# A change to a kernel

A Trainium2 kernel in raw Bass. Each change is traced through the code before it is run; then its result is given, and at the end why.

## The inputs

From the reference program:

~~~python
D_MODEL = 1024
BATCH = 1
SEQ = 256
DEPTH = 2
GRID_W = 64
CTX_LEN = 256
N_EVEN = (DEPTH + 1) // 2
N_ODD = DEPTH // 2
EPS = 1e-6
ROPE_HEAD_DIM = 64
ROPE_FREQS = ROPE_HEAD_DIM // 4
ROPE_BASE = 10000.0
SC_WIDTH = D_MODEL // 2
DA_HEADS = 4
DA_HEAD_DIM = ROPE_HEAD_DIM
DA_V_DIM = 2 * DA_HEAD_DIM
DA_QK_WIDTH = DA_HEADS * 2 * DA_HEAD_DIM
DA_WIDTH = DA_HEADS * DA_V_DIM
Q_BLOCK = 128
EVEN_SPLITS = (SC_WIDTH, 2 * SC_WIDTH, 3 * SC_WIDTH, 3 * SC_WIDTH + DA_QK_WIDTH, 3 * SC_WIDTH + 2 * DA_QK_WIDTH)
EVEN_IN = 3 * SC_WIDTH + 2 * DA_QK_WIDTH + DA_WIDTH
EVEN_OUT = SC_WIDTH + DA_WIDTH
POOL_WINDOWS = (2, 4, 8, 16)
POOL_RADII = tuple(w // 2 for w in POOL_WINDOWS)
POOL_GROUPS = 4
POOL_WIDTH = D_MODEL // 2
POOL_GROUP_DIM = POOL_WIDTH // POOL_GROUPS
RET_HEADS = 4
RET_QK_DIM = ROPE_HEAD_DIM
RET_V_DIM = 2 * RET_QK_DIM
RET_QK_WIDTH = RET_HEADS * RET_QK_DIM
RET_WIDTH = RET_HEADS * RET_V_DIM
RET_CHUNK = 128
ODD_OUT = POOL_WIDTH + RET_WIDTH
TOP_K = 4
def setup_inputs(seed=0):
    out = dict(first_inputs(seed))
    for name, value in second_inputs(seed + 1).items():
        if name != "x":
            out[name + "_2"] = value
    return out
def setup_inputs(seed=0):
    import zlib
    import numpy as np
    out = dict(_drawn_inputs(seed))
    spreads = {}
    factors = {'da_q_norm': 5.52,
     'da_k_norm': 4.811,
     'da_lq1': 7.666,
     'da_lk1': 8.0,
     'da_lq2': 6.449,
     'da_lk2': 8.0,
     'da_subln_g': 2.728,
     'pool_scale': 3.641,
     'ret_gn_g': 6.269,
     'ffn_conv_b': 8.0,
     'g_post_mix_2': 2.937,
     'attn_norm_w_2': 2.945,
     'hgrn_lb_2': 3.703,
     'hgrn_norm_w_2': 6.402,
     'g_post_ffn_2': 4.393,
     'b_router_2': 4.231,
     'b_gu_2': 8.0,
     'b_down_2': 8.0}
    for name, (base, spread) in spreads.items():
        noise = np.random.default_rng([zlib.crc32(name.encode()), seed]).standard_normal(out[name].shape)
        drawn = base * np.exp(spread * noise) if base else spread * noise
        out[name] = __import__('jax').numpy.asarray(drawn.astype(out[name].dtype))
    for name, factor in factors.items():
        out[name] = (out[name] * factor).astype(out[name].dtype)
    return out
~~~

## The kernel

This version passes the check below. Parts that the changes do not touch are left out, as marked.

~~~python
from contextlib import ExitStack
import numpy as np
import concourse.bass as bass
from concourse import mybir
ALU = mybir.AluOpType
ACT = mybir.ActivationFunctionType
AX = mybir.AxisListType
F32 = mybir.dt.float32
I32 = mybir.dt.int32
P = 128
D = 1024
DC = D // P
S = 256
T2 = 512
# ... lines 15 to 18 left out
NE = 32
CAP = 64
MAXB = S * 4 // CAP + NE
RING = 12
NARROW = 7
# ... lines 24 to 33 left out
TAB = [("ones", 256), ("eps", 1), ("ident", 128), ("bd64", 128), ("rot", 128), ("cos", 256), ("sin", 256),
# ... lines 35 to 37 left out
def offsets(spec):
    at, out = 0, {}
    for name, n in spec:
        out[name] = (at, n)
        at += n
    return out, at
VOFF, NV = offsets(VEC)
TOFF, NT = offsets(TAB)
VLATE, TLATE = VOFF["mod_b1"][0], TOFF["tri"][0]
def tables():
    t = {}
    p = np.arange(P)
    t["ident"] = np.eye(P)
# ... lines 51 to 82 left out
def program(nc, xin, vec, tab, late, brouter, mod_w, ev_w_in, ev_w_out, od_w_in, od_w_out, pool_w,
            ffn_w_up, ffn_w_down, w_ada, w_in2, w_out2, w_router, w_gu, w_down, out):
    with ExitStack() as ctx:
        def sb(name, shape, dt=F32):
            return ctx.enter_context(nc.sbuf_tensor(name, shape, dt))
        def sem(name):
            return ctx.enter_context(nc.semaphore(name))
# ... lines 90 to 106 left out
        bank = [ctx.enter_context(nc.psum_tensor(f"bank{i}", [P, 512], F32)) for i in range(8)]
        def V(name, a=0, b=None):
            at, n = VOFF[name]
            return vecs[:, at + a:at + (n if b is None else b)]
        def V1(name, i=0):
            return V(name, i, i + 1)
        def C(name, a=0, b=None):
            at, n = TOFF[name]
            return tabs[:, at + a:at + (n if b is None else b)]
        ident, ones, bd64, rotm = C("ident"), C("ones", 0, P), C("bd64"), C("rot")
# ... lines 117 to 134 left out
        def G(name):
            if name not in names:
                names[name] = sem(name)
            return names[name]
# ... lines 139 to 151 left out
        def full(eng, key):
            b, n = turn[key]
            eng.wait_ge(bank_full[b], n + 1)
            return bank[b]
# ... lines 156 to 210 left out
        XG = big[:, 5, :]
# ... lines 212 to 218 left out
        AV = big[:, 9, :]
        AC = big[:, 10, :]
# ... lines 221 to 224 left out
        OH = big[:, 23, 4 * CAP:6 * CAP].rearrange("p (l s) -> p l s", l=2)
        BG = tmp[:, 1, :]
# ... lines 227 to 257 left out
        def pair_banks(i, half):
            return [bank[4 * (i % 2) + x][:, 0:half] for x in range(4)]
        PAIR_SLOT = {}
# ... lines 261 to 264 left out
        ACC = [at_half[6:8], at_half[3:5], at_half[5:7], at_half[7:8], at_half[8:9], at_half[9:10],
# ... lines 266 to 277 left out
        def _(pe):
            pending = [0]
            def mm(o, l, r, start, stop, inc=None):
                ins = pe.matmul(o, l, r, start=start, stop=stop, skip_group_check=True)
                if inc is not None:
                    ins.then_inc(inc, 1)
# ... lines 284 to 287 left out
            def claim(key, b=None):
# ... lines 289 to 295 left out
                return bank[b], bank_full[b]
# ... lines 297 to 324 left out
            def modulation(m, part):
                w = (mod_w[0], mod_w[1], w_ada[0])[m].rearrange("(p t) n -> p t n", t=8)
                bk, fl = claim(("mr", m, part), 7)
                for s in range(4):
                    ws = slot((w[:, 2 * s:2 * s + 2, D * part:D * part + D], 2048)).rearrange("p (k n) -> p k n", k=2)
                    for k in range(2):
                        t = 2 * s + k
                        for g in range(4):
                            mm(bk[32 * g:32 * g + 32, 0:256], cs[:, t, :], ws[:, k, 256 * g:256 * g + 256],
                               t == 0, t == 7, fl if t == 7 and g == 3 else None)
                    done()
            def reduce(m, part):
                i = SUMMED.index((m, part))
                ws = ACC[i]
# ... lines 339 to 342 left out
                for x, acc in enumerate(ws):
                    last = x == len(ws) - 1
# ... lines 345 to 348 left out
            def turn_rows(m, part):
                freed(pe, ("mr", m, part))
                bk, fl = claim(("mod", m, part), 6 if m == 0 or (m == 1 and part % 2 == 0) else 7)
                for i in range(2):
                    ins = pe.transpose(bk[:, P * i:P * i + P], rows[:, part % 2, P * i:P * i + P], ident)
                ins.then_inc(fl, 1)
            def project(keys, src, n, T, wait=True, first=0, tok0=0):
                ws = slot(src).rearrange("p (k n) -> p k n", k=8)
                for cc, key in enumerate(keys):
                    bk, fl = claim(key)
                    for k in range(DC):
                        if wait:
                            hwait(n, k)
                        mm(bk[:, 0:T], ws[:, k, P * cc:P * cc + P], hT[:, k, tok0:tok0 + T],
                           k == 0, k == DC - 1, fl if k == DC - 1 else None)
                done()
            def project_rows(tag, w, c0, n, tiles, cols=range(2)):
                for s in cols:
                    ws = slot(colsrc(w, c0 + 256 * s)).rearrange("p (k n) -> p k n", k=8)
                    for tt in tiles:
                        bk, fl = claim((tag, s, tt))
                        for k in range(DC):
                            hwait(n, k)
                            mm(bk[:, 0:256], hT[:, k, P * tt:P * tt + P], ws[:, k, :],
                               k == 0, k == DC - 1, fl if k == DC - 1 else None)
                    done()
            def contract(tag, w, srcs, T, waits, behind=None, between=None):
                ng = (len(srcs) + 7) // 8
                for pair in range(4):
                    b2 = [claim((tag, 2 * pair + cc)) for cc in range(2)]
                    for g in range(ng):
                        k0, k1 = 8 * g, min(8 * g + 8, len(srcs))
                        ws = slot(colsrc(w, 256 * pair, 256, k0, k1)).rearrange("p (k n) -> p k n", n=256)
                        for cc in range(2):
                            for k in range(k0, k1):
# ... lines 384 to 386 left out
                                mm(b2[cc][0][:, 0:T], ws[:, k - k0, P * cc:P * cc + P], srcs[k],
# ... lines 388 to 393 left out
            def ffn_seven(l, T):
# ... lines 395 to 400 left out
                def weights(ws, kh, nh):
                    return [ws[:, 4 * kh + k, P * nh:P * nh + P] for k in range(4)]
# ... lines 403 to 448 left out
                PAIR_SLOT["down", l] = len(places)
# ... lines 450 to 522 left out
            def turn_p(u):
# ... lines 524 to 527 left out
                for i in range(nk):
                    ins = pe.transpose(bk[:, P * i:P * i + P], tmp[:, 2 * (u % 2), P * i:P * i + P], ident)
# ... lines 530 to 538 left out
            def fill(u, held):
                ws = held.rearrange("p (k n) -> p k n", k=8)
                if u < 4:
                    bk, fl = claim(("v0", 1, u))
                    for k in range(DC):
                        mm(bk[:, 0:256], hT[:, k, P * u:P * u + P], ws[:, k, :], k == 0, k == DC - 1,
                           fl if k == DC - 1 else None)
                else:
                    part, j = FILL[u]
                    bk, fl = claim(("g", part, j))
                    for k in range(DC):
                        mm(bk[:, :], ws[:, k, P * (j % 2):P * (j % 2) + P], hT[:, k, :], k == 0, k == DC - 1,
# ... lines 551 to 617 left out
            ws = slot((pool_w[0].rearrange("g c d -> c g d"), 512))
            for g in range(4):
                pe.wait_ge(G("pooled"), g + 1)
                bk, fl = claim(("pw", g))
                mm(bk[:, 0:S], ws[:, P * g:P * g + P], RCAT[g], True, True, fl)
# ... lines 623 to 651 left out
            def a_turn(pair):
                for u in pair:
                    pe.wait_ge(G("a_p"), u + 1)
                    bk, fl = claim(("apt", u), 6 + u % 2)
                    for i in range(4):
                        ins = pe.transpose(bk[:, P * i:P * i + P], tmp[:, u % 4, P * i:P * i + P], ident)
                    ins.then_inc(fl, 1)
            def a_pv(pair):
# ... lines 660 to 663 left out
                for i in range(len(hs)):
                    for kt in range(qt + 1):
                        for u, (bk, fl) in zip(pair, bks):
                            h = A2[u][1][i]
                            q0 = 64 * (h % 2)
                            at = P * (i * (qt + 1) + kt)
                            last = i == len(hs) - 1 and kt == qt
                            mm(bk[q0:q0 + 64, P * i:P * i + P], VA[kt][:, 64 * h:64 * h + 64],
                               tmp[:, 4 + u % 2, at:at + P], i == 0 and kt == 0, last, fl if last else None)
            def hgrn_turn(h):
                pe.wait_ge(G("g_ready"), h + 1)
                bk, fl = claim(("kdt", h), 7)
                for tt in range(2):
                    ins = pe.transpose(bk[:, P * tt:P * tt + P], KD[h][:, P * tt:P * tt + P], ident)
# ... lines 678 to 738 left out
            for i in range(4):
                for q in range(4):
                    ins = mm(bk[NE * q:NE * q + NE, P * i:P * i + P], V("bgu")[:, 4 * q + i::16], ident, i == 0, i == 3)
            ins.then_inc(fl, 1)
            bk, fl = claim("bd")
            for i in range(2):
                for r in range(4):
                    ins = mm(bk[NE * r:NE * r + NE, P * i:P * i + P], V("bdn")[:, 2 * r + i::8], ident, i == 0, i == 1)
# ... lines 747 to 752 left out
                hwait(5, k)
                mm(bk[NE * s:NE * s + NE, 0:S], wr[:, k, :], hT[:, k, 0:S], k < 4, k >= 4, fl if k == DC - 1 else None)
            freed(pe, "lp")
            for tt in range(2):
                bk, fl = claim(("lg", tt))
                mm(bk[:, 0:NE], LP[:, P * tt:P * tt + P], C("fold4"), True, False)
                mm(bk[:, 0:NE], ones[0:1, :], brow[0:1, :], False, True, fl)
            def turn_h2(tt):
                for g in range(2):
                    bk, fl = claim(("h2", tt, g), 6 + g)
                    for i in range(4):
                        ins = pe.transpose(bk[:, P * i:P * i + P], hT[:, 4 * g + i, P * tt:P * tt + P], ident)
                    ins.then_inc(fl, 1)
            turn_h2(0)
            turn_rows(2, 5)
            pe.wait_ge(G("mask"), 2)
            for tt in range(2):
                bk, fl = claim(("rank", tt))
                mm(bk[:, 0:NE], C("tri"), msk[:, tt, :], True, tt == 0, fl if tt == 0 else None)
                if tt:
                    mm(bk[:, 0:NE], ones, msk[:, 0, :], False, True, fl)
            bk, fl = claim("count")
            for tt in range(2):
                mm(bk[:, 0:NE], ones, msk[:, tt, :], tt == 0, tt == 1, fl if tt else None)
            turn_h2(1)
            pe.wait_ge(G("diag"), 1)
            bk, fl = claim("tab")
            mm(bk[:, 0:2 * (MAXB + 1)], ones, diag, True, True, fl)
            pe.wait_ge(G("gates"), 1)
            bk, fl = claim("gt")
            for tt in range(2):
                for r in range(4):
                    ins = mm(bk[NE * r:NE * r + NE, P * tt:P * tt + P], gate[:, tt, :], ident, tt == 0, tt == 1)
            ins.then_inc(fl, 1)
            base = len(stream)
            MOE["slot0"] = base
            for s in range(RING):
                place()
            def wslot(s, e):
                i, uses, last = places[base + s]
                pe.wait_ge(w_full[i], e * 16 + 16 * (uses + 1))
                return wring[:, i, :]
            def xmm(o, l, r, start, stop, inc=None):
                ins = pe.matmul(o, l, r, start=start, stop=stop, skip_group_check=True)
                if inc is not None:
                    ins.then_inc(inc, 1)
            def halves(bk, i):
                return bk[CAP * i:CAP * i + CAP, :]
            def kchunk(x, k):
                at = P * (k % 4) + CAP * (k // 4)
                return x[:, at:at + CAP]
            def gather(sels, inc):
                pe.wait_ge(G("m_sel"), sels)
                for tt in range(2):
                    for i in range(2):
                        last = tt == 1 and i == 1
                        xmm(halves(bank[7], i), SEL[:, tt, :], H2[:, tt, T2 * i:T2 * i + T2], tt == 0, tt == 1,
                            G("m_rows") if last else inc if (tt == 0 and i == 0) else None)
            def flip(dst, src, n, inc):
# ... lines 812 to 822 stand in the diff
                    xmm(bank[7][0:1, 0:CAP], IDS[:, tt:tt + 1], SEL[:, tt, :], tt == 0, tt == 1,
                        G("m_rows") if tt else inc)
# ... lines 825 to 831 stand in the diff
                    for q in range(4):
                        inc = None
                        if t == 7 and q % 2:
                            inc = G("m_glu") if q == 1 else G("m_lin")
                        elif t < 7 and q == 3:
# ... lines 837 to 845 stand in the diff
                        for i in range(2):
# ... lines 847 to 854 stand in the diff
                            YK[CAP * i:CAP * i + CAP, P * c4:P * c4 + P], SGT[CAP * i:CAP * i + CAP, :],
                            False, False, inc if c == 7 else None)
            for b in range(4, 8):
                pe.wait_ge(bank_free[b], turns[b])
            freed(pe, "bg")
            pe.wait_ge(G("tables"), 2)
            gather(1, None)
            nblk = pe.value_load(itab[0:1, 2, MAXB:MAXB + 1], min_val=NE, max_val=MAXB - 1)
# ... lines 863 to 872 stand in the diff
            accs = [claim(("acc", r), r)[0] for r in range(4)]
            for i in range(2):
                for r in range(4):
# ... lines 876 to 908 stand in the diff
            pe.wait_ge(G("m_sgt"), nblk)
            pe.wait_ge(G("m_yk"), nblk)
            scatter(G("moe_done"))
            pe.wait_ge(G("m_lin_in"), nblk)
            for n, c in enumerate((0, 1, 2, 3, 6, 7, 4, 5)):
                if c < 6:
                    pe.wait_ge(G("fin_sq_act"), c + 1)
                else:
                    pe.wait_ge(G("fin_sq_dve"), 1)
                mm(bank[4][:, 0:S], ones, hT[:, c, 0:S], n == 0, n == DC - 1, G("fin_stat") if n == DC - 1 else None)
        @block.scalar
        def _(act):
            chain = [0]
            def link(ins):
                chain[0] += 1
                ins.then_inc(G("act_chain"), 1)
                act.wait_ge(G("act_chain"), chain[0])
            def A(o, i, f, **kw):
                return act.activation(o, i, f, **kw)
            def rstd(key, o, n, width):
                bk = full(act, key)
                r = A(o, bk[:, 0:width], ACT.Ln, scale=1.0 / n, bias=C("eps"))
                release(r, key)
                freed(act, key)
                return A(o, o, ACT.Exp, scale=-0.5)
            def logs():
                act.preload_act_table_set("natural_log_exp_and_others")
            def norm_root(n, ready):
                m, part, T = NORM[n]
                if n in (0, 2, 4):
                    logs()
                for c in range(DC):
                    ready(c)
                    A(hT[:, c, 0:T], xT[:, c, 0:T], ACT.Square).then_inc(G("x_squared"), 1)
                rstd(("stat", n), tmp[:, 0, 0:T], D, T).then_inc(G("rstd"), 1)
            def norm_affine(n):
                m, part, T = NORM[n]
                act.wait_ge(G("gsc"), n + 1)
                for c in range(DC):
                    act.wait_ge(G("x_scaled"), DC * n + c + 1)
                    for hf in range(T // S):
                        ins = A(hT[:, c, S * hf:S * hf + S], hT[:, c, S * hf:S * hf + S], ACT.Identity,
                                scale=gsc[:, n, c, hf:hf + 1], bias=modv[:, m, 8 * part + c, hf:hf + 1])
                    ins.then_inc(G("h_ready"), 1)
                if n in IN_NORM:
                    take_rows(*IN_NORM[n])
            def norm(n, ready):
                norm_root(n, ready)
                if n == 1:
                    take_rows(0, 5)
                norm_affine(n)
            def ffn_seven(l, T):
                half = T // 2
                for i in range(NPAIR + 1):
                    if i < NPAIR:
                        act.wait_ge(G(f"st_prod{l}"), PRODUCTS[i, "first"])
                        if i >= 2:
                            act.wait_ge(G(f"st_c22{l}"), i - 1)
                        A(PART[i % 2][0][:, 0:half], pair_banks(i, half)[0], ACT.Copy).then_inc(G(f"st_p1{l}"), 1)
                    jj = (i - 1) // 2
                    if i % 2:
                        act.wait_ge(G(f"st_out{l}"), i)
                        act.wait_ge(G(f"st_c11{l}"), i)
                        for c in range(2):
# ... lines 973 to 975 left out
                            A(tmp[:, j % 4, 0:T], COUT[0][:, c, 0:T], ACT.Identity, scale=V1(f"fcw_{l}", FC + j),
                              bias=V1(f"fcb_{l}", j)).then_inc(G(f"ffn_mid{l}"), 1)
                    if i < NPAIR:
# ... lines 979 to 984 left out
                        A(COUT[i % 2][:, 0, 0:half], pair_banks(i, half)[0], ACT.Copy).then_inc(G(f"st_c11{l}"), 1)
# ... lines 986 to 990 left out
            def take_rows(m, part):
# ... lines 992 to 995 left out
                release(A(rows[:, part % 2, :], bk[:, 0:256], ACT.Copy), ("mr", m, part))
# ... lines 997 to 1016 left out
            for c in range(8):
# ... lines 1018 to 1020 left out
                A(big[:, c, :], bk[:, :], ACT.Copy)
# ... lines 1022 to 1027 left out
            def take_v(s, tt):
                bk = full(act, ("v0", s, tt))
                release(A(Vt(tt)[:, 256 * s:256 * s + 256], bk[:, 0:256], ACT.Copy), ("v0", s, tt))
# ... lines 1031 to 1034 left out
            def exps(u):
# ... lines 1036 to 1040 left out
                for m in range(2):
                    bk = full(act, ("s", u, m))
                    release(A(tmp[:, 2 * (u % 2) + m, 0:w], bk[:, 0:w], ACT.Exp, scale=0.125,
                              bias=sm[:, 8 + 8 * (u % 2) + m:9 + 8 * (u % 2) + m],
                              accum_out=sm[:, 10 + 8 * (u % 2) + m:11 + 8 * (u % 2) + m]), ("s", u, m))
            def copy_pt(u):
# ... lines 1047 to 1051 left out
                release(A(tmp[:, 4 + u % 2, 0:w], bk[:, 0:w], ACT.Copy), ("pt", u))
            def copy_o(u):
                h, qt = UNITS[u]
                bk = full(act, ("o", u))
                release(A(Oh(h)[:, P * qt:P * qt + P], bk[:, 0:P], ACT.Copy), ("o", u))
            def copy_c(j):
                bk = full(act, ("g", 1, j))
                release(A(big[:, 20 + j, :], bk[:, :], ACT.Copy), ("g", 1, j))
# ... lines 1060 to 1084 left out
            link(A(sm[:, 24:32], sm[:, 24:32], ACT.Copy, scale=-1.0))
# ... lines 1086 to 1093 left out
            for i in range(2):
                bk = full(act, ("rk", i))
                release(A(RK[i], bk[:, :], ACT.Copy), ("rk", i))
            decay(1)
            for i in range(2):
                bk = full(act, ("rq", i))
                release(A(RQ[i], bk[:, 0:S], ACT.Copy, scale=0.125), ("rq", i))
            decay(2)
            for s in range(2):
                for tt in range(4):
                    bk = full(act, ("v1", s, tt))
                    release(A(RV[tt][:, 256 * s:256 * s + 256], bk[:, 0:256], ACT.Copy), ("v1", s, tt))
# ... lines 1106 to 1110 left out
            for g in range(4):
                bk = full(act, ("rp", g))
                release(A(RCAT[g], bk[:, 0:S], ACT.Copy), ("rp", g))
            for h in range(4):
                bk = full(act, ("ro", h))
                A(RO[h], bk[:, 0:S], ACT.Copy)
# ... lines 1117 to 1136 left out
            def take_projection(key, dst):
                bk = full(act, key)
                release(A(dst, bk[:, 0:S], ACT.Copy), key)
# ... lines 1140 to 1156 left out
            def a_exp(u):
# ... lines 1158 to 1161 left out
                for i in range(len(hs)):
                    ins = A(tmp[:, u % 4, w * i:w * i + w], tmp[:, u % 4, w * i:w * i + w], ACT.Exp,
                            bias=st[:, i:i + 1], accum_out=st[:, 4 + i:5 + i])
                ins.then_inc(G("a_exp"), 1)
            def a_copy(u):
# ... lines 1167 to 1169 left out
                release(A(tmp[:, 4 + u % 2, :], bk[:, :], ACT.Copy), ("apt", u))
            def a_take(u):
# ... lines 1172 to 1175 left out
                A(a2_heads(OA_ALL, u), o, ACT.Copy)
                release(A(a2_heads(hT[:, :, S:T2], u), o, ACT.Square), ("ao", u))
            def copy_kdt(h):
# ... lines 1179 to 1181 left out
                release(A(KDT[h % 2], bk[:, 0:S], ACT.Copy), ("kdt", h))
            def take_or(h):
                bk = full(act, ("or", h))
                A(OR[h], bk[:, 0:S], ACT.Copy)
# ... lines 1186 to 1194 left out
            take_rows2("ir", IR, 0)
            a_take(0)
            a_take(1)
            a_exp(4)
            a_exp(5)
            take_rows2("ir", IR, 1)
            a_copy(2)
            a_copy(3)
            copy_kdt(0)
            a_take(2)
            a_take(3)
            copy_kdt(1)
            a_copy(4)
            a_copy(5)
            take_or(0)
            a_take(4)
            a_take(5)
            copy_kdt(2)
            take_or(1)
            copy_kdt(3)
            for c in range(4):
                rstd(("as2", c), tmp[:, 4 + c // 2, S * (c % 2):S * (c % 2) + S], 64, S).then_inc(G("as_rstd"), 1)
            take_or(2)
            take_or(3)
            for h in range(4):
                rstd(("or2", h), tmp[:, h // 2, S * (h % 2):S * (h % 2) + S], P, S).then_inc(G("or_rstd"), 1)
            act.wait_ge(G("pgain"), 1)
            for c in range(DC):
                bk = full(act, ("wo2", c))
                A(Y2[c], bk[:, 0:S], ACT.Copy, scale=pgain[:, c:c + 1])
                release(A(hT[:, c, 0:S], bk[:, 0:S], ACT.Square), ("wo2", c))
            rstd("post", tmp[:, 0, 0:S], D, S).then_inc(G("post_rstd"), 1)
            take_rows(2, 5)
            bk = full(act, "bg")
            release(A(BG, bk[:, :], ACT.Copy), "bg")
            bk = full(act, "bd")
            release(A(BD, bk[:, 0:S], ACT.Copy), "bd")
            norm(5, lambda c: act.wait_ge(G("x_mixed"), c + 1))
            bk = full(act, "lp")
            release(A(LP, bk[:, 0:S], ACT.Copy), "lp")
            def take_h2(tt):
                for g in range(2):
                    bk = full(act, ("h2", tt, g))
                    release(A(H2[:, tt, T2 * g:T2 * g + T2], bk[:, :], ACT.Copy), ("h2", tt, g))
            take_h2(0)
            for tt in range(2):
                act.wait_ge(G("neg_top"), tt + 1)
                A(rt[:, 32 * tt:32 * tt + 32], lg[:, tt, :], ACT.Exp, bias=sm[:, 104 + tt:105 + tt]).then_inc(G("gate_exp"), 1)
            take_h2(1)
            bk = full(act, "gt")
            release(A(GT, bk[:, 0:S], ACT.Copy), "gt")
            def take_rows_x(n):
                act.wait_ge(G("m_rows"), n)
                A(XS, bank[7][:, :], ACT.Copy).then_inc(G("m_rows_out"), 1)
            def take_columns(n):
                act.wait_ge(G("m_xn"), n - 2)
                act.wait_ge(G("m_lin"), n - 1)
                A(XG, XN, ACT.Copy).then_inc(G("m_xg"), 1)
            def sig(n):
# ... lines 1254 to 1261 stand in the diff
            act.wait_ge(G("tables"), 2)
            nblk = act.value_load(itab[0:1, 2, MAXB:MAXB + 1], min_val=NE, max_val=MAXB - 1)
            take_rows_x(1)
            sig(1)
            take_rows_x(2)
            take_act(1)
            with act.Fori(1, nblk) as b:
                take_g(b)
                sig(b + 1)
                take_columns(b + 2)
                take_act(b + 1)
            take_g(nblk)
            logs()
            act.wait_ge(G("moe_done"), 1)
            for c in range(6):
                A(hT[:, c, 0:S], bank[c // 2][:, S * (c % 2):S * (c % 2) + S], ACT.Square).then_inc(G("fin_sq_act"), 1)
            act.wait_ge(G("fin_stat"), 1)
            link(A(tmp[:, 0, 0:S], bank[4][:, 0:S], ACT.Ln, scale=1.0 / D, bias=C("eps")))
            A(tmp[:, 0, 0:S], tmp[:, 0, 0:S], ACT.Exp, scale=-0.5).then_inc(G("fin_rstd"), 1)
        @block.vector
        def _(dve):
            chain = [0]
            v = dve
            def link(ins):
                chain[0] += 1
                ins.then_inc(G("dve_chain"), 1)
                dve.wait_ge(G("dve_chain"), chain[0])
            def TT(o, a, b, op):
                return v.tensor_tensor(o, a, b, op)
            def TS(o, a, s1, s2, op0, op1=None):
                return v.tensor_scalar(o, a, s1, s2, op0, op1) if op1 is not None else v.tensor_scalar(o, a, s1, None, op0)
            def STT(o, a, s1, b, op0, op1):
                return v.scalar_tensor_tensor(o, a, s1, b, op0, op1)
            MUL, ADD, SUB = ALU.mult, ALU.add, ALU.subtract
            def modulation(m, part):
                w = 2 if m < 2 else 1
                key = ("mod", m, part)
                bk = full(dve, key)
                mv = modv[:, m, 8 * part:8 * part + 8, :].rearrange("p (g i) w -> p g i w", i=2)
                bs = V(f"mod_b{m}", 8 * part, 8 * part + 8).rearrange("p (g i) -> p g i", i=2)
                tr = bk[:, 0:256].rearrange("p (i g w) -> p g i w", i=2, g=4)
                for x in range(w):
                    ins = TT(mv[:, :, :, x], tr[:, :, :, 2 if m == 2 else x], bs, ADD)
                release(ins, key)
                if part % 3 == 1:
                    freed(dve, key)
                    gain = (("n1_0", "n2_0"), ("n1_1", "n2_1"), ("gpm", "gpf"))[m][part // 3]
                    STT(gsc[:, 2 * m + part // 3, :, 0:w], modv[:, m, 8 * part:8 * part + 8, 0:w], 1.0,
                        V(gain).unsqueeze(2).to_broadcast([P, DC, w]), ADD, MUL).then_inc(G("gsc"), 1)
            def norm(n):
                T = NORM[n][2]
                dve.wait_ge(G("rstd"), n + 1)
                for c in range(DC):
                    TT(hT[:, c, 0:T], xT[:, c, 0:T], tmp[:, 0, 0:T], MUL).then_inc(G("x_scaled"), 1)
            def residual(tag, m, part, T):
                for c in range(DC):
                    bk = full(dve, (tag, c))
                    for hf in range(T // S):
                        ins = STT(xT[:, c, S * hf:S * hf + S], bk[:, S * hf:S * hf + S],
                                  modv[:, m, 8 * part + c, hf:hf + 1], xT[:, c, S * hf:S * hf + S], MUL, ADD)
# ... lines 1322 to 1337 left out
            def residual_pair(tag, m, part, pair, T):
                for c in (2 * pair, 2 * pair + 1):
                    bk = full(dve, (tag, c))
                    for hf in range(T // S):
                        ins = STT(xT[:, c, S * hf:S * hf + S], bk[:, S * hf:S * hf + S],
                                  modv[:, m, 8 * part + c, hf:hf + 1], xT[:, c, S * hf:S * hf + S], MUL, ADD)
                    release(ins, (tag, c))
            def weight_sums(l, i):
                at, uses, last = places[PAIR_SLOT[l, i]]
                ws = wring[:, at, :].rearrange("p (k n) -> p k n", k=8)
                b11, b12, b21, b22 = ws[:, 0:4, 0:P], ws[:, 0:4, P:], ws[:, 4:8, 0:P], ws[:, 4:8, P:]
                t1, t2, t3, t4 = (WSUM[i % 2][:, t] for t in range(4))
                dve.wait_ge(w_full[at], 16 * (uses + 1))
# ... lines 1351 to 1483 left out
            def att_p(u):
# ... lines 1485 to 1487 left out
                e0, e1 = tmp[:, 2 * (u % 2), 0:w], tmp[:, 2 * (u % 2) + 1, 0:w]
# ... lines 1489 to 1491 left out
                link(TS(e1, e1, sm[:, o + 5:o + 6], sm[:, 4:5], MUL, MUL))
                STT(e0, e0, sm[:, o + 4:o + 5], e1, MUL, SUB).then_inc(G("att_p"), 1)
# ... lines 1494 to 1706 left out
                bk = full(dve, ("rank", tt))
                release(STT(posn[:, tt, :], bk[:, 0:NE], 1000.0, msk[:, tt, :], ADD, MUL), ("rank", tt))
                freed(dve, ("rank", tt))
                TS(posn[:, tt, :], posn[:, tt, :], -1000.0, None, ADD)
            nb = lr[:, 0, :]
            bk = full(dve, "count")
            link(TS(nb, bk[:, 0:NE], float(CAP), 1.0, ALU.is_gt, ADD))
            for i in range(2, 4):
                ins = STT(nb, bk[:, 0:NE], float(CAP * i), nb, ALU.is_gt, ADD)
                if i == 2:
                    link(ins)
            release(ins, "count")
            freed(dve, "count")
            link(v.tensor_tensor_scan(cum, C("ones", 0, NE), nb, 0.0, MUL, ADD))
            minus_p = C("rbase", 0, 1)
            link(TS(le, cum, minus_p, 0.0, ADD, ALU.is_le))
            link(TT(le2, le, cum, MUL))
            v.tensor_reduce(col[:, 0:1], le, AX.X, ADD)
            link(v.tensor_reduce(col[:, 1:2], le2, AX.X, ALU.max))
            TS(col[:, 0:1], col[:, 0:1], float(NE - 1), None, ALU.min)
            link(TS(col[:, 2:3], col[:, 1:2], minus_p, -float(CAP), ADD, MUL))
            TS(diag[:, 0:MAXB + 1], C("ident", 0, MAXB + 1), col[:, 0:1], None, MUL)
            link(TS(diag[:, MAXB + 1:], C("ident", 0, MAXB + 1), col[:, 2:3], None, MUL))
            TS(sm[:, 126:127], sm[:, 32:33], 1.0, None, MUL).then_inc(G("diag"), 1)
            for tt in range(2):
                TS(IDS[:, tt:tt + 1], minus_p, -1.0, float(P * tt), MUL, ADD)
            TS(itab[:, 1, 0:NE], cum, -1.0, None, ADD)
            link(v.tensor_copy(itab[:, 2, MAXB:MAXB + 1], cum[:, NE - 1:NE]))
            TS(sm[:, 123:124], sm[:, 32:33], 1.0, None, MUL).then_inc(G("tables"), 1)
            for tt in range(2):
                dve.wait_ge(G("gate_exp"), tt + 1)
                link(v.tensor_tensor_reduce(out=gate[:, tt, :], in0=rt[:, 32 * tt:32 * tt + 32], in1=msk[:, tt, :],
                                            scale=1.0, scalar=0.0, op0=MUL, op1=ADD,
                                            accum_out=sm[:, 106 + tt:107 + tt]))
                link(v.reciprocal(sm[:, 108 + tt:109 + tt], sm[:, 106 + tt:107 + tt]))
                link(TS(gate[:, tt, :], gate[:, tt, :], sm[:, 108 + tt:109 + tt], None, MUL))
            TS(sm[:, 125:126], sm[:, 32:33], 1.0, None, MUL).then_inc(G("gates"), 1)
            bk = full(dve, "tab")
            v.tensor_copy(itab[:, 0, :], bk[:, 0:MAXB + 1])
            release(v.tensor_copy(offt, bk[:, MAXB + 1:2 * (MAXB + 1)]), "tab")
            freed(dve, "tab")
            TS(sm[:, 124:125], sm[:, 32:33], 1.0, None, MUL).then_inc(G("tables"), 1)
            def select(e, b):
                for tt in range(2):
                    ins = TS(SEL[:, tt, :], C("iota", 0, CAP), offt[:, bass.ds(b, 1)], posn[:, tt, bass.ds(e, 1)], ADD,
                             ALU.is_equal)
                ins.then_inc(G("m_sel"), 1)
            def one_hot(e):
                one = C("fold").rearrange("p (l e) -> p l e", l=2)[:, :, bass.ds(e, 1)]
                v.tensor_copy(OH, one.to_broadcast([P, 2, CAP])).then_inc(G("m_oh"), 1)
            def gselect(e, b, n):
                for tt in range(2):
                    ins = TS(SGS[:, tt, :], C("iota"), offt[:, bass.ds(b, 1)], posn[:, tt, bass.ds(e, 1)], ADD,
                             ALU.is_equal)
                ins.then_inc(G("m_gs_raw"), 1)
                dve.wait_ge(G("m_gs_raw"), n)
                for tt in range(2):
                    ins = TS(SGS[:, tt, :], SGS[:, tt, :], gate[:, tt, bass.ds(e, 1)], None, MUL)
                ins.then_inc(G("m_gs"), 1)
# ... lines 1766 to 1774 stand in the diff
                dve.wait_ge(G("m_lin_in"), n)
                STT(LI, LI, 1.0, GL, ADD, MUL).then_inc(G("m_prod"), 1)
                dve.wait_ge(G("m_prod"), n)
                dve.wait_ge(G("m_sig"), n)
                TT(AV, LI, SI, MUL).then_inc(G("m_act"), 1)
            def take_ids(n, held):
                dve.wait_ge(G("m_rows"), n + 1)
                if held is not None:
                    dve.wait_ge(G("m_xn"), held)
                v.tensor_copy(ITOK[0:1, :], bank[7][0:1, 0:CAP]).then_inc(G("m_tok"), 1)
            def take_y(n):
                dve.wait_ge(G("m_y"), n)
                v.tensor_copy(YK, bank[6][:, :]).then_inc(G("m_yk"), 1)
            dve.wait_ge(G("tables"), 2)
            nblk = dve.value_load(itab[0:1, 2, MAXB:MAXB + 1], min_val=NE, max_val=MAXB - 1)
            one_hot(0)
            select(0, 0)
            e1 = dve.value_load(itab[0:1, 0, 1:2], min_val=0, max_val=NE - 1)
# ... lines 1793 to 1800 stand in the diff
            take_x(2)
            take_ids(2, None)
            with dve.Fori(1, nblk) as b:
                ep = dve.value_load(itab[0:1, 0, bass.ds(b - 1, 1)], min_val=0, max_val=NE - 1)
                en = dve.value_load(itab[0:1, 0, bass.ds(b + 1, 1)], min_val=0, max_val=NE - 1)
                es = dve.value_load(itab[0:1, 0, bass.ds(b + 2, 1)], min_val=0, max_val=NE - 1)
                take_y(b)
# ... lines 1808 to 1816 stand in the diff
            gselect(el, nblk - 1, nblk)
            take_y(nblk)
            dve.wait_ge(G("moe_done"), 1)
            link(v.tensor_copy(big[:, 19, :], bank[3][:, :]))
            y = big[:, 19, :].rearrange("p (c s) -> p c s", s=S)
            TT(hT[:, 6:8, 0:S], y, y, MUL).then_inc(G("fin_sq_dve"), 1)
            dve.wait_ge(G("fin_rstd"), 1)
            for c in range(DC):
                ins = STT(YF[c], bank[c // 2][:, S * (c % 2):S * (c % 2) + S], fgain[:, c:c + 1], tmp[:, 0, 0:S], MUL, MUL)
                if c < DC - 1:
                    ins.then_inc(G("y_final"), 1)
                else:
                    link(ins)
                    TT(xT[:, c, 0:S], xT[:, c, 0:S], YF[c], ADD).then_inc(G("x_last"), 1)
        @block.gpsimd
        def _(pool):
            source = hT.rearrange("p (i c) t -> p i c t", i=2)
            target = XN.rearrange("p (c i s) -> p i c s", c=4, i=2)
            pool.wait_ge(G("tables"), 2)
            nblk = pool.value_load(itab[0:1, 2, MAXB:MAXB + 1], min_val=NE, max_val=MAXB - 1)
            with pool.Fori(1, nblk) as b:
                pool.wait_ge(G("m_tok"), b)
                pool.wait_ge(G("m_xg"), b + 1)
                pool.tensor_tensor(PACE, IDS[0:1, 0:1], IDS[0:1, 1:2], ALU.add)
                for g in range(CAP // 16):
                    _, toks = nc.values_load_multi_w_load_instructions(
                        ITOK[0:1, 16 * g:16 * g + 16], engines=[pool.engine], min_val=0, max_val=S - 1,
                        skip_runtime_bounds_check_because="each is 0 or the number of one token, below S")
                    for i, t in enumerate(toks):
                        s = 16 * g + i
                        ins = pool.tensor_copy(target[:, :, :, s:s + 1], source[:, :, :, bass.ds(t, 1)])
                ins.then_inc(G("m_xn"), 1)
            for c in range(DC - 1):
                pool.wait_ge(G("y_final"), c + 1)
                pool.tensor_tensor(xT[:, c, 0:S], xT[:, c, 0:S], YF[c], ALU.add).then_inc(G("x_final"), 1)
        @block.sync
        def _(sp):
            sp.dma_start(xT[:, :, :], xin).then_inc(G("x_loaded"), 16)
            n0 = MOE["slot0"]
            def load(n, src, w):
                i = places[n][0]
                sp.dma_start(wring[:, i, 0:w] if len(src.shape) == 2 else
                             wring[:, i, 0:w].rearrange("p (k n) -> p k n", k=src.shape[1]),
                             src).then_inc(w_full[i], 16)
            def wait_free(n):
                i, uses, last = places[n]
                if last >= 0:
                    sp.wait_ge(w_used, min(last + 1, n))
                if last == PAIR_SLOT["back", 0]:
                    for part in range(5):
                        full(sp, ("mr", 1, part))
                if last == PAIR_SLOT["back", 1]:
                    full(sp, ("mr", 2, 1))
                    full(sp, ("mr", 2, 2))
            def load_mod(n):
                m, part = SUMMED[n // 8]
                t = n % 8
                if n == 0:
                    sp.wait_ge(w_used, PAIR_SLOT["free"])
                if n == 8:
# ... lines 1877 to 1885 left out
            at = PAIR_SLOT["down", 0] + NARROW - 1
            beside = {PAIR_SLOT["out"] + NARROW - 1: range(0, 8), at: range(8, 16), at + 1: range(16, 28),
                      at + 2: range(28, 38), at + 3: range(38, 48), PAIR_SLOT["down", 1] + NARROW - 1: range(48, 56),
                      PAIR_SLOT["down", 1] + NARROW: range(56, 64)}
# ... lines 1890 to 1902 left out
            with sp.Fori(1, NE) as e:
                c = sp.value_load(itab[0:1, 1, bass.ds(e - 1, 1)], min_val=0, max_val=MAXB - 2)
                for s in range(RING):
                    sp.wait_ge(G("moe_used"), c * RING + (s + 1))
# ... lines 1907 to 1956 left out
~~~

## The check

Each version is built for the chip and then run in the instruction-level simulator with its race detector on. The run must end, and the outputs must be finite and agree with the reference within bounds. A version can fail by a data race, a semaphore race, a deadlock, NaN or inf, wrong values, a read of memory that it has not written, or a refusal by the build. The simulator fills memory that was never written with NaN and refuses most reads of bytes that still belong to an earlier tile. The race detector takes semaphore waits and drains, with what follows from them, as order. Queue order serves between TensorE's matmuls and transposes, except in the row-tile case below; on another engine it does not order a compute instruction's write after an earlier compute instruction's read, whatever the distance. It also counts as data races, when nothing orders them, two engines on one PSUM bank and 32-partition quadrant, reads included; two matmuls from different row tiles of one tiling mode into one bank and quadrant; and two Pool instructions in which different Q7 cores both read or both write the same 16 partitions, the cores being counted from each operand's start partition. A wait on an engine's compute instruction covers its earlier compute instructions. Most reads of SBUF or PSUM bytes last written under another tensor's name are refused, padding included.

## Change 1, to the kernel above

~~~diff
--- before.py
+++ after.py
@@ -812,11 +812,12 @@
                 for c in range(n):
                     ins = pe.transpose(dst[:, P * c:P * c + P], src[:, P * c:P * c + P], ident)
                 ins.then_inc(inc, 1)
-            def turn_act():
-                for c in range(4):
+            def turn_act(hf):
+                for c in (2 * hf, 2 * hf + 1):
                     at = 256 * (c // 2) + c % 2
-                    ins = pe.transpose(bank[6][:, P * c:P * c + P], AV[:, at:at + 255:2], ident)
-                ins.then_inc(G("m_at"), 1)
+                    ins = pe.transpose(bank[6 + c // 2][:, P * c:P * c + P], AV[:, at:at + 255:2], ident)
+                    if c % 2:
+                        ins.then_inc(G("m_at"), 1)
             def token_ids(sels, inc):
                 pe.wait_ge(G("m_sel"), sels)
                 for tt in range(2):
@@ -825,7 +826,7 @@
             def bias():
                 for hf, i in ((0, 0), (1, 1), (0, 1), (1, 0)):
                     rows_of = slice(64 * hf, 64 * hf + 64)
-                    xmm(halves(bank[4 + hf], i), OH[rows_of, i, :], BG[rows_of, :], False, False)
+                    xmm(halves(bank[4 + hf], i), OH[rows_of, i, :], BG[rows_of, :], True, False)
             def gate_up(ts, e, first=None):
                 for t in ts:
                     ws = wslot(t, e)
@@ -837,9 +838,11 @@
                             inc = G("moe_used")
                         elif t == 0 and q == 0:
                             inc = first
-                        xmm(halves(bank[4 + q // 2], q % 2), kchunk(XG, t), ws[:, T2 * q:T2 * q + T2], t == 0, t == 7, inc)
-            def down(e, ss=range(4)):
+                        xmm(halves(bank[4 + q // 2], q % 2), kchunk(XG, t), ws[:, T2 * q:T2 * q + T2], False, t == 7, inc)
+            def down(e, n, ss=range(4)):
                 for s in ss:
+                    if s < 2:
+                        pe.wait_ge(G("m_ac"), 2 * n + s - 1)
                     ws = wslot(GUC + s, e).rearrange("p (j n) -> p j n", j=2)
                     for j in range(2):
                         k = 2 * s + j
@@ -847,8 +850,10 @@
                             last = j == 1 and i == 1
                             xmm(halves(bank[6], i), kchunk(AC, k), ws[:, j, T2 * i:T2 * i + T2], k == 0, k == 7,
                                 (G("m_y") if s == 3 else G("moe_used")) if last else None)
-            def scatter(inc=None):
+            def scatter(inc=None, halfway=None):
                 for c4 in range(4):
+                    if c4 == 2 and halfway:
+                        halfway()
                     for i in range(2):
                         c = 4 * i + c4
                         xmm(bank[c // 2][:, S * (c % 2):S * (c % 2) + S],
@@ -863,10 +868,9 @@
             pe.wait_ge(G("m_rows_out"), 1)
             flip(bank[7], XS, 4, G("m_x"))
             pe.wait_ge(G("m_oh"), 1)
+            bias()
             pe.wait_ge(G("m_xg"), 1)
-            gate_up(range(1), 0)
-            bias()
-            gate_up(range(1, 8), 0)
+            gate_up(range(8), 0)
             gather(2, G("moe_used"))
             freed(pe, "bd")
             freed(pe, "gt")
@@ -876,33 +880,37 @@
                     of = slice(NE * r, NE * r + NE)
                     xmm(accs[r][:, S * i:S * i + S], BD[of, P * i:P * i + P], GT[of, :], i == 0, True)
             pe.wait_ge(G("m_act"), 1)
-            turn_act()
+            turn_act(0)
             pe.wait_ge(G("m_rows_out"), 2)
             flip(bank[7], XS, 4, G("m_x"))
-            pe.wait_ge(G("m_ac"), 1)
-            down(0, range(2))
             pe.wait_ge(G("m_xg"), 2)
+            turn_act(1)
+            pe.wait_ge(G("m_lin_in"), 1)
+            pe.wait_ge(G("m_oh"), 2)
+            bias()
+            down(0, 1, range(2))
             token_ids(3, None)
-            down(0, range(2, 4))
+            down(0, 1, range(2, 4))
             with pe.Fori(1, nblk) as b:
                 e = pe.value_load(itab[0:1, 0, bass.ds(b, 1)], min_val=0, max_val=NE - 1)
-                pe.wait_ge(G("m_oh"), b + 1)
-                pe.wait_ge(G("m_lin_in"), b)
                 pe.wait_ge(G("m_xg"), b + 1)
-                gate_up(range(1), e, G("moe_used"))
-                bias()
-                gate_up(range(1, 2), e)
+                gate_up(range(2), e, G("moe_used"))
                 pe.wait_ge(G("m_gs"), b)
                 flip(bank[7], SGS.rearrange("p t s -> p (t s)"), 2, G("m_gt"))
                 gate_up(range(2, 8), e)
                 pe.wait_ge(G("m_sgt"), b)
                 token_ids(b + 3, G("moe_used"))
+                def banks_read():
+                    pe.wait_ge(G("m_oh"), b + 2)
+                    pe.wait_ge(G("m_lin_in"), b + 1)
                 pe.wait_ge(G("m_yk"), b)
-                scatter()
+                scatter(None, banks_read)
+                bias()
                 pe.wait_ge(G("m_act"), b + 1)
-                turn_act()
-                pe.wait_ge(G("m_ac"), b + 1)
-                down(e)
+                turn_act(0)
+                pe.wait_ge(G("m_tok"), b + 1)
+                turn_act(1)
+                down(e, b + 1)
             pe.wait_ge(G("m_xg"), nblk + 1)
             pe.wait_ge(G("m_gs"), nblk)
             flip(bank[7], SGS.rearrange("p t s -> p (t s)"), 2, G("m_gt"))
@@ -1254,8 +1262,9 @@
                 act.wait_ge(G("m_glu_in"), n)
                 A(SI, GL, ACT.Sigmoid, scale=1.702).then_inc(G("m_sig"), 1)
             def take_act(n):
-                act.wait_ge(G("m_at"), n)
-                A(AC, bank[6][:, :], ACT.Copy).then_inc(G("m_ac"), 1)
+                for hf in range(2):
+                    act.wait_ge(G("m_at"), 2 * n + hf - 1)
+                    A(AC[:, S * hf:S * hf + S], bank[6 + hf][:, S * hf:S * hf + S], ACT.Copy).then_inc(G("m_ac"), 1)
             def take_g(n):
                 act.wait_ge(G("m_gt"), n)
                 A(SGT, bank[7][:, 0:S], ACT.Copy).then_inc(G("m_sgt"), 1)
@@ -1766,9 +1775,10 @@
             def take_x(n):
                 dve.wait_ge(G("m_x"), n)
                 v.tensor_copy(XG, bank[7][:, :]).then_inc(G("m_xg"), 1)
-            def activate(n):
+            def activate(n, e):
                 dve.wait_ge(G("m_glu"), n)
                 TS(GL, bank[4][:, :], 7.0, None, ALU.min).then_inc(G("m_glu_in"), 1)
+                one_hot(e)
                 dve.wait_ge(G("m_lin"), n)
                 TS(LI, bank[5][:, :], 7.0, -7.0, ALU.min, ALU.max).then_inc(G("m_lin_in"), 1)
                 dve.wait_ge(G("m_glu_in"), n)
@@ -1793,8 +1803,7 @@
             dve.wait_ge(G("m_rows"), 1)
             select(e1, 1)
             take_x(1)
-            activate(1)
-            one_hot(e1)
+            activate(1, e1)
             e2 = dve.value_load(itab[0:1, 0, 2:3], min_val=0, max_val=NE - 1)
             dve.wait_ge(G("m_rows"), 2)
             select(e2, 2)
@@ -1808,9 +1817,8 @@
                 gselect(ep, b - 1, b)
                 dve.wait_ge(G("m_rows"), b + 2)
                 select(es, b + 2)
-                activate(b + 1)
+                activate(b + 1, en)
                 take_ids(b + 2, b)
-                one_hot(en)
             fgain = sm[:, 112:120]
             TT(fgain, V("gqf"), modv[:, 2, 40:48, 0], MUL)
             el = dve.value_load(itab[0:1, 0, bass.ds(nblk - 1, 1)], min_val=0, max_val=NE - 1)
~~~

### Trace

1. The hunks, in order.
- `turn_act(hf)`: two transposes per call; c = 0, 1 go to `bank[6]` columns 0:256, c = 2, 3 to `bank[7]` columns 256:512; `m_at` rises twice per block.
- `bias`: the four matmuls into `bank[4]` and `bank[5]` get `start=True`.
- `gate_up`: `start` is always False. `down(e, n, ss)` waits `m_ac >= 2n + s - 1` for s < 2.
- `scatter`: a callback at `c4 == 2`.
- PE prologue: `bias()` precedes `gate_up(range(8), 0)`; `turn_act` is split; a second `bias()` sits behind `m_lin_in >= 1` and `m_oh >= 2`.
- PE loop: `bias()` moves to the end of the trip; the `m_oh` and `m_lin_in` waits move into `banks_read`; new wait `m_tok >= b + 1`.
- `take_act`: two copies, from `bank[6]` and `bank[7]`; `m_ac` rises twice.
- `activate(n, e)`: `one_hot(e)` moves between the GL write and the `m_lin` wait; both callers are adjusted.

2. Do the start flags of `bias` destroy a partial sum? The order is (hf, i) = (0,0), (1,1), (0,1), (1,0): `bank[4]` partitions 0:64, `bank[5]` 64:128, `bank[4]` 64:128, `bank[5]` 0:64. The Trainium skill, page "PSUM — Partial Sum Buffer", gives the zero region as the bank times the quadrants written. Each of the four covers two quadrants that no other one touches, over all 512 columns. The bits are then set, and `gate_up` with `start=False` adds. Both writes to `bank[4]` use operand partitions 0:64 and both to `bank[5]` use 64:128, so one bank never sees two row tiles from `bias`. The sums are right.

3. Is every `gate_up` preceded by one `bias`, with the right expert? Block 1: `one_hot(0)`, `m_oh` = 1, first `bias()`. Block 2 (trip b = 1): `activate(1, e1)` makes `m_oh` = 2, second `bias()`. Trip b: `activate(b + 1, en)` makes `m_oh` = b + 2, with `en` = itab[b + 1], the expert of trip b + 1. In the last trip, b = nblk - 1, the `bias()` is surplus; `fin_stat` later restarts `bank[4]` with `n == 0`. DVE's read of `bank[5]` is covered by `m_lin_in >= nblk` in `banks_read`. Counts agree.

4. Does `bias` overwrite banks 4 and 5 before DVE has read them? DVE reads `bank[4]` in `TS(GL, ...)` and `bank[5]` in `TS(LI, ...)`, which increments `m_lin_in`. PE waits `m_lin_in >= b + 1` (1 in the prologue), and a wait on that instruction covers the earlier GL read. Closed by `banks_read`.

5. Is `OH` rewritten while a `bias` reads it? `one_hot` now follows `dve.wait_ge(G("m_glu"), n)`. `m_glu` is incremented at t = 7, q = 1 of the `gate_up` for block n, which PE issues after the `bias` of block n, so the wait covers that read. The reverse direction is `m_oh`. Both directions hold.

6. `m_at` and `m_ac` by hand. Prologue, n = 1: ACT waits `m_at` 1 and 2; PE waits `m_ac` 1 (s = 0) and 2 (s = 1). Trip b = 1, n = 2: 3 and 4. Trip b = 10: 21 and 22. `kchunk(AC, k)` has `at = P * (k % 4) + CAP * (k // 4)`: k = 0, 1 read columns 0:64 and 128:192 (first half); k = 2, 3 read 256:320 and 384:448 (second half, after s = 1). The first `down` matmul writes `bank[6]` after `m_ac` = 2n - 1, the copy out of `bank[6]`. ACT's next write of `AC` waits `m_at`, incremented by a PE instruction after the previous `down`. Each semaphore has one incrementing engine.

7. New use of `bank[7]`, prologue. PE writes it in `flip(bank[7], XS, ...)`; DVE reads it in `take_x(2)`, `m_xg` = 2. PE waits `m_xg >= 2` before `turn_act(1)`. ACT then reads columns 256:512 and makes `m_ac` = 2. `down(0, 1, range(2))` waits for 2 at s = 1, and `token_ids(3, None)` writes `bank[7]` only after that. DVE's `take_ids(2, None)` waits `m_rows >= 3`, so it follows ACT's read by way of PE. Ordered throughout.

8. `bank[7]` in the loop, who reads `bank[7][0:1, 0:CAP]`? `token_ids(3)` makes `m_rows` = 3; `take_ids(2, None)` reads it, `m_tok` = 1. In trip b, `token_ids(b + 3)` makes `m_rows` = b + 3; `take_ids(b + 2, b)` waits for b + 3, reads, and makes `m_tok` = b + 1. The new `pe.wait_ge(G("m_tok"), b + 1)` matches exactly: 2 for b = 1, nblk for the last trip. The transposes into quadrant 0 of `bank[7]`, and ACT's read behind `m_at`, follow the DVE read. `take_g(b)` was already covered by `m_sgt >= b`. The next trip's `flip` follows `m_ac >= 2(b + 1)` in `down`, and the final `flip` likewise. No two engines meet on the bank.

9. Can the new `m_tok` wait close a cycle? `take_ids(b + 2, b)` needs `m_rows >= b + 3` (issued by PE earlier in the trip), `activate(b + 1)` done, and `m_xn >= b`. Pool trip b needs `m_tok >= b` (previous DVE trip, or the prologue for b = 1) and `m_xg >= b + 1`. For b = 1 that is `take_x(2)`. For b = 2, `m_xg` = 3 comes from ACT trip 1, `take_columns(3)`, which waits `m_xn >= 1` and `m_lin >= 2`, both met in trip 1. ACT runs `take_columns(b + 2)` before `take_act(b + 1)`; it needs `m_xn >= b` and `m_lin >= b + 1`, neither of which depends on `turn_act(1)` of trip b. No cycle.

10. Can `banks_read` stall? It needs `activate(b + 1)` to pass its `bank[5]` read. Before that DVE runs `take_y(b)` (`m_y >= b`, from the previous `down`), `gselect`, the wait `m_rows >= b + 2`, `select(es, b + 2)`, then `m_glu` and `m_lin >= b + 1` from `gate_up(range(2, 8), e)`. All PE producers precede `scatter`. `token_ids(b + 3)` needs `m_sel >= b + 3`: three selects in the prologue plus one per trip, issued before `activate`. In the prologue `m_oh >= 2` and `m_lin_in >= 1` come from `activate(1, e1)`, already past since `m_act >= 1`.

11. Removed waits. At the loop head `m_oh >= b + 1` and `m_lin_in >= b` are gone; the previous trip's `banks_read` waited for those same values. `m_ac >= b + 1` is replaced as in step 6. `bank[6]` before `turn_act(0)` is still guarded by `m_yk >= b`. The `moe_used` increments remain on t = 0, q = 0, on q = 3 for t < 7, on the prologue's `gather`, on the loop's `token_ids` and in `down`; their number is unchanged.

12. First `bias()` now runs before `m_xg >= 1`. It follows the `bank_free` waits for banks 4 to 7, `freed(pe, "bg")` for `BG` and `m_oh >= 1`. New neighbours on PE: `bias` follows `scatter`, which writes banks 0 to 3 only. In the prologue `down` follows `bias` into `bank[6]`, another bank. The pair `bias` and `gate_up` on banks 4 and 5 mixes a 64-row tiling with full 128-row operands, not two row tiles of one mode. Operands stay fp32, PSUM read by ACT; no space is added.

13. Weighing. No step found a fault. The riskiest new access is `turn_act(1)` writing `bank[7]` while DVE may read its quadrant 0; it is closed by `pe.wait_ge(G("m_tok"), b + 1)` in the loop and `pe.wait_ge(G("m_xg"), 2)` in the prologue. The forecast is a pass.

Verdict before the run: it passes the check (chance of passing: 85 in 100).

### Result

The version passed the check. It also gave the right result on a Trainium2 chip.

## Why change 1 passed

A near version failed with a data race:

~~~text
PsumBankConflict: PSUM bank conflict (core 0): PE WRITE(bank7) and the earlier DVE READ(bank7) both use PSUM bank 7, partitions 0-31, and nothing orders them: the earlier instruction is DVE instruction #1229 and engine PE is only synchronized with DVE instructions through #1228.
Prior Instruction I-8848 : DVE TensorCopy wait:S[m_xn]>=R[DVE_DVE___fori_8719_i_snap_8722] out=[dt.int32@rows_set+448:[[512, 1], [1, 64]]] in=[dt.float32@bank7_set:[[512, 1], [1, 64]]]  update:S[m_tok]++1
[cut]
~~~

From that version to this one:

~~~diff
--- before.py
+++ after.py
@@ -824,6 +824,5 @@
                     xmm(bank[7][0:1, 0:CAP], IDS[:, tt:tt + 1], SEL[:, tt, :], tt == 0, tt == 1,
                         G("m_rows") if tt else inc)
-            def bias(n):
-                pe.wait_ge(G("m_oh"), n)
+            def bias():
                 for hf, i in ((0, 0), (1, 1), (0, 1), (1, 0)):
                     rows_of = slice(64 * hf, 64 * hf + 64)
@@ -852,6 +851,8 @@
                             xmm(halves(bank[6], i), kchunk(AC, k), ws[:, j, T2 * i:T2 * i + T2], k == 0, k == 7,
                                 (G("m_y") if s == 3 else G("moe_used")) if last else None)
-            def scatter(inc=None):
+            def scatter(inc=None, halfway=None):
                 for c4 in range(4):
+                    if c4 == 2 and halfway:
+                        halfway()
                     for i in range(2):
                         c = 4 * i + c4
@@ -867,5 +868,6 @@
             pe.wait_ge(G("m_rows_out"), 1)
             flip(bank[7], XS, 4, G("m_x"))
-            bias(1)
+            pe.wait_ge(G("m_oh"), 1)
+            bias()
             pe.wait_ge(G("m_xg"), 1)
             gate_up(range(8), 0)
@@ -885,5 +887,6 @@
             turn_act(1)
             pe.wait_ge(G("m_lin_in"), 1)
-            bias(2)
+            pe.wait_ge(G("m_oh"), 2)
+            bias()
             down(0, 1, range(2))
             token_ids(3, None)
@@ -898,10 +901,13 @@
                 pe.wait_ge(G("m_sgt"), b)
                 token_ids(b + 3, G("moe_used"))
+                def banks_read():
+                    pe.wait_ge(G("m_oh"), b + 2)
+                    pe.wait_ge(G("m_lin_in"), b + 1)
                 pe.wait_ge(G("m_yk"), b)
-                scatter()
-                pe.wait_ge(G("m_lin_in"), b + 1)
-                bias(b + 2)
+                scatter(None, banks_read)
+                bias()
                 pe.wait_ge(G("m_act"), b + 1)
                 turn_act(0)
+                pe.wait_ge(G("m_tok"), b + 1)
                 turn_act(1)
                 down(e, b + 1)
~~~

The new split makes `turn_act(1)` transpose into `bank[7]` columns 256:512, across all 128 partitions. In the same trip `take_ids(b + 2, b)` reads `bank[7][0:1, 0:CAP]` on DVE. The columns differ, but the Trainium skill, page "PSUM — Partial Sum Buffer", states that two engines on one bank and 32-partition quadrant collide even at disjoint columns. The message counts the same way: bank 7, partitions 0-31.

The near version had no wait between `turn_act(0)` and `turn_act(1)`. Its last DVE wait was `m_act >= b + 1`, and DVE issues `take_ids` after `activate`, so that wait stops short of the copy. The message names I-8848, the TensorCopy that waits `m_xn` and raises `m_tok`, and says PE was ordered only through #1228, one before #1229. The PE instruction is cut from the message. In the loop, the transposes of `turn_act(1)` are the only PE writes to `bank[7]` between the `m_act` wait and the next `m_gs` wait.

`pe.wait_ge(G("m_tok"), b + 1)` closes this: `m_tok` is 1 after the prologue and b + 1 after trip b. Before the change `turn_act` wrote only `bank[6]`, and the next `bank[7]` write waited `m_gs`, which covers the copy. The chip run also gave the right result.

The trace in hindsight. Step 8 decided it: it counted `m_tok` to b + 1 and tied the new wait to the DVE read of `bank[7]`, the read named in the near version's message. Step 13 named that same access and line. Step 12 rested on lines that are left out: the body of `freed(pe, "bg")` and the counts in `turns`. The pass settles step 12's reading that `bias` followed by `gate_up` on banks 4 and 5 is no row-tile conflict, and step 9's finding of no cycle.

To carry over. When a change moves a PE write onto another PSUM bank, list every DVE or ACT access to that bank and quadrant, at any columns. Then check that PE is ordered after each earlier one of them: by a wait on that access itself or on a later compute instruction of the same engine, or by what follows from other waits and drains.
